# A change to a kernel

A Trainium2 kernel in raw Bass. Each change is traced through the code before it is run; then its result is given, and at the end why.

## The inputs

From the reference program:

~~~python
D_MODEL = 1024
BATCH = 1
SEQ = 256
DEPTH = 2
HEAD_DIM = 64
A_HEADS = 8
B_HEADS = 4
C_HEADS = 4
A_WIDTH = A_HEADS * HEAD_DIM
B_WIDTH = B_HEADS * HEAD_DIM
C_WIDTH = C_HEADS * HEAD_DIM
MIX_WIDTH = A_WIDTH + B_WIDTH + C_WIDTH
MOBA_BLOCK = 256
MOBA_TOPK = 3
MOBA_QCHUNK = 128
RET_CHUNK = 256
MLSTM_CHUNK = 128
PAD_MULT = 256
CONV_K = 4
RMS_EPS = 1e-6
HEAD_NORM_EPS = 1e-5
ROPE_BASE = 10000.0
SPLIT_SIZES = [A_WIDTH] * 4 + [B_WIDTH] * 4 + [C_WIDTH] * 5 + [C_HEADS, C_HEADS]
N_IN = sum(SPLIT_SIZES)
DEPTH_2 = 1
GRID_W = 64
D_MIX = D_MODEL
N_Q_HEADS = 8
N_KV_HEADS = 2
GQA_GROUP = N_Q_HEADS // N_KV_HEADS
ATTN_W = N_Q_HEADS * HEAD_DIM
KV_W = N_KV_HEADS * HEAD_DIM
LRU_W = D_MIX - ATTN_W
LRU_BLOCKS = 8
LRU_BW = LRU_W // LRU_BLOCKS
LRU_C = 8.0
CONV_W = 4
CONV_PAD_L = 2
ROPE_THETA = 10000.0
ROPE_HALF = HEAD_DIM // 2
Q_BLOCK = 128
N_EXPERTS = 32
TOP_K = 4
D_FF = D_MODEL
SWIGLU_ALPHA = 1.702
SWIGLU_LIMIT = 7.0
MOE_BLOCK = 256
NORM_EPS = 1e-5
def setup_inputs(seed=0):
    out = dict(first_inputs(seed))
    for name, value in second_inputs(seed + 1).items():
        if name != "x":
            out[name + "_2"] = value
    return out
def setup_inputs(seed=0):
    import zlib
    import numpy as np
    out = dict(_drawn_inputs(seed))
    spreads = {}
    factors = {'b_gate_2': 8.0, 'b_up_2': 24.172, 'b_down_2': 8.0}
    for name, (base, spread) in spreads.items():
        noise = np.random.default_rng([zlib.crc32(name.encode()), seed]).standard_normal(out[name].shape)
        drawn = base * np.exp(spread * noise) if base else spread * noise
        out[name] = __import__('jax').numpy.asarray(drawn.astype(out[name].dtype))
    for name, factor in factors.items():
        out[name] = (out[name] * factor).astype(out[name].dtype)
    return out
~~~

## The kernel

This version passes the check below. Parts that the changes do not touch are left out, as marked.

~~~python
from contextlib import ExitStack
import numpy as np
import concourse.bass as bass
from concourse import mybir
F32 = mybir.dt.float32
I32 = mybir.dt.int32
U32 = mybir.dt.uint32
ALU = mybir.AluOpType
ACT = mybir.ActivationFunctionType
AX = mybir.AxisListType.X
P = 128
D = 1024
S = 256
TC = S // P
KC = D // P
HD = 64
DEPTH = 2
# ... lines 18 to 21 left out
E = 32
# ... lines 23 to 25 left out
QD = D // Q
SLOTS = 6
SLOT = 4096
CAUSAL = 3 * P
LRU_C, SWIGLU_ALPHA, SWIGLU_LIMIT = 8.0, 1.702, 7.0
RMS_EPS, HEAD_EPS, NORM_EPS = 1e-6, 1e-5, 1e-5
SCALE = HD ** -0.5
IN_GROUPS = [(4096, 264), (3072, 512), (0, 512), (512, 512), (3584, 512),
# ... lines 34 to 36 left out
BLOCK2_TURNS = 6
GATE_UP_LOADS = [(w, h) for h in range(2) for w in ("w_gate_2", "w_up_2")]
DOWN_LOADS = [("w_down_2", h) for h in range(2)]
EXPERT_TURNS = len(GATE_UP_LOADS) + len(DOWN_LOADS)
TR_L, PJ_L, SC_L = 16, 18, 27
ARG_L, RES_L, POW_L = 8, 10, 4
# ... lines 43 to 48 stand in the diff
BIAS_ROUND = 4
MAX_BLOCKS = 64
PACK_DOWNS, PACK_COUNT = 64, 512
TABLE = MAX_BLOCKS + S // T
FIRST_EXPERTS = 2
N_ROWS1 = 28
# ... lines 55 to 122 left out
def build(nc, ins, out):
    consts_at = ins["consts_at"]
    ctx = ExitStack()
    with ctx:
        def sb(name, shape, dt=F32):
            return ctx.enter_context(nc.sbuf_tensor(name, shape, dt))
        def sem(name):
            return ctx.enter_context(nc.semaphore(name))
        ring = sb("ring", [P, SLOTS + 2, SLOT])
        def before(slot, at, shape):
            n = int(np.prod(shape))
            a = ring[:, SLOTS + slot, at:at + n]
# ... lines 135 to 141 left out
        x_mem = sb("x_mem", [P, TC * D + 6 * CAUSAL + 8 * S + C_HEADS * CAUSAL])
        x_mem5, mem34 = x_mem[:, 0:TC * D + 6 * CAUSAL], x_mem[:, TC * D + 6 * CAUSAL:]
        x = x_mem5[:, 0:TC * D].rearrange("p (c d) -> p c d", c=TC)
        xn = sb("xn", [P, TC, D])
# ... lines 146 to 151 left out
        roww = sb("roww", [P, D])
        qkw = sb("qkw", [P, 2, HD])
        brout = sb("brout", [P, E])
        small = sb("small", [P, 256])
# ... lines 156 to 160 left out
        mem5 = x_mem5[:, TC * D:]
# ... lines 162 to 178 left out
        xn_flat = xn[:, :, :].rearrange("p c d -> p (c d)")
# ... lines 180 to 201 left out
        neg2, sum2, half_b = small[:, 80:88], small[:, 88:96], small[:, 192:208]
# ... lines 203 to 206 left out
        def lam(i):
            return small[:, 136 + 8 * i:144 + 8 * i]
# ... lines 209 to 228 left out
        quarter = [slice(T * q, T * (q + 1)) for q in range(Q)]
        stacked = piece(E)
        w2q = const[:, free_at + 2 * D + S:free_at + 2 * D + 2 * S]
        logitsT = mem1[:, 6 * QD:7 * QD]
        same = in_use[:, 128:128 + TC * TOPK * E].rearrange("p (c k e) -> p c k e", c=TC, k=TOPK)
        gatesT = mem4[0:E, D:D + S]
        placeT = mem4[0:E, D + S:D + 2 * S]
        bias, bdown = const[0:2 * E, free_at:free_at + D], const[2 * E:3 * E, free_at:free_at + D]
        gates_down = const[2 * E:3 * E, free_at + D:free_at + D + S]
# ... lines 238 to 240 left out
        u_sb, tanh_g = (const[0:2 * T, free_at + D + 512 * i:free_at + D + 512 * (i + 1)] for i in range(2))
# ... lines 242 to 250 left out
        weight_slot = [ring[:, n, :] for n in range(8)] + [x_mem5[:, 0:SLOT]]
        assert len(weight_slot) == RING
# ... lines 253 to 259 left out
        x_in, consts_in = [sem(f"x_in{c}") for c in range(TC)], sem("consts_in")
        rows_in = sem("rows_in")
        ident_in = sem("ident_in")
        params_in, roww_in = sem("params_in"), sem("roww_in")
        w_in_slot = [sem(f"w_in_slot{i}") for i in range(SLOTS + 2)]
        expert_in = [sem(f"expert_in{i}") for i in range(RING)]
        half_used, down_used = sem("half_used"), sem("down_used")
        banks_clear = sem("banks_clear")
        load_begun = sem("load_begun")
        x_ready, xh_ready, sq_ready = sem("x_ready"), sem("xh_ready"), sem("sq_ready")
        xn_ready = sem("xn_ready")
        xw_ready = sem("xw_ready")
        tr_ready, tr_used = sem("tr_ready"), sem("tr_used")
        pj_ready, pj_used = sem("pj_ready"), sem("pj_used")
        sc_ready, sc_used = sem("sc_ready"), sem("sc_used")
        out_ready = sem("out_ready")
        act_arg, act_res = sem("act_arg"), sem("act_res")
        pow_arg, pow_res = sem("pow_arg"), sem("pow_res")
        probs_ready = sem("probs_ready")
        decay_ready, decay_squared = sem("decay_ready"), sem("decay_squared")
        qkC_ready, rotB_ready = sem("qkC_ready"), sem("rotB_ready")
        yC_ready, yB_ready = sem("yC_ready"), sem("yB_ready")
        fills = sem("fills")
        dve_step = sem("dve_step")
        xc_ready, lru_w_in, lru_w_zero = sem("xc_ready"), sem("lru_w_in"), sem("lru_w_zero")
        qk_ready, lru_ready, y2_ready = sem("qk_ready"), sem("lru_ready"), sem("y2_ready")
        bias_in, bdown_in, wr_in = sem("bias_in"), sem("bdown_in"), sem("wr_in")
        mask_ready, gates_ready, count_ready = sem("mask_ready"), sem("gates_ready"), sem("count_ready")
        tables_ready, first_ready = sem("tables_ready"), sem("first_ready")
        x_used, bias_added, counts_0 = sem("x_used"), sem("bias_added"), sem("counts_0")
        spread_ready, at_spot_ready, earlier_ready = sem("spread_ready"), sem("at_spot_ready"), sem("earlier_ready")
# ... lines 291 to 296 stand in the diff
        class Steps:
            def __init__(self, eng, s, base=0):
                self.eng, self.s, self.base, self.n = eng, s, base, 0
            def go(self, i):
                i.then_inc(self.s, 1)
                self.n += 1
# ... lines 303 to 308 left out
        def param(dst, src):
            param_loads.append((dst, src))
# ... lines 311 to 315 left out
        for name, key, pat in (("norm1_g_2", "norm1", "(c p) -> c p"), ("conv_w_2", "conv_w", "t (c p) -> (t c) p"),
# ... lines 317 to 320 left out
            src = ins[name][0].rearrange(pat, p=P)
            param(rows[COL2[key]:COL2[key] + src.shape[0], :], src)
# ... lines 323 to 331 left out
        def _(sp):
            sp.dma_start(x[:, 0, :], ins["x"][0, 0:P, :]).then_inc(x_in[0], 16)
            sp.dma_start(const[:, 0:2 * P], ins["consts"][:, 0:2 * P]).then_inc(ident_in, 16)
            def load(slot, dst, src):
                sp.dma_start(dst, src).then_inc(w_in_slot[slot], 16)
            def load_cols(slot, w, c0, n):
                load(slot, ring[:, slot, 0:KC * n].rearrange("p (k n) -> p k n", n=n),
                     w[:, c0:c0 + n].rearrange("(k p) n -> p k n", p=P))
            def slot_free(turn, l):
                if turn >= SLOTS:
                    sp.wait_ge(pj_ready, l * PJ_L + (PJ_0 + 2 * (turn - SLOTS + 1)))
                elif turn in (3, 4):
                    sp.wait_ge(out_ready, l * OUT_L + (OUT_0 - 4 + turn))
                else:
                    sp.wait_ge(pj_ready, l * PJ_L + [1, 3, 5, 0, 0, 1][turn])
                sp.sem_inc(load_begun, 1)
            for l in range(DEPTH):
                w_in, w_out = ins["w_in"][l], ins["w_out"][l]
                for turn in range(LAYER_TURNS - 1):
# ... lines 351 to 355 left out
                    if l == 0 and turn == 2:
                        sp.dma_start(const[:, 2 * P:], ins["consts"][:, 2 * P:]).then_inc(consts_in, 16)
                    if l == 0 and turn == 3:
                        for dst, src in param_loads:
                            sp.dma_start(dst, src).then_inc(params_in, 16)
                        sp.dma_start(gb_all[:, :, :], ins["gate_bias"].rearrange("l (g h) -> h l g", g=2),
                                     allow_slow_non_contiguous=True).then_inc(params_in, 16)
            for turn in range(BLOCK2_TURNS):
                slot_free(turn, DEPTH)
                if turn < len(IN2_GROUPS):
                    load_cols(turn, ins["w_in_2"][0], *IN2_GROUPS[turn])
                else:
                    load_cols(turn, ins["w_out_2"][0], 512 * (turn - len(IN2_GROUPS)), 512)
# ... lines 369 to 375 stand in the diff
                if n >= E * EXPERT_TURNS - 2:
                    return E - 1, n - E * EXPERT_TURNS + EXPERT_TURNS
                e, at = divmod(n - 4, EXPERT_TURNS)
                return (e + 1, at) if at < 4 else (e, at)
            def free_before_experts(n):
                if n < 4:
                    sp.wait_ge(pj_ready, PJ_0 + DEPTH * PJ_L + [4, 4, 6, 16][n])
                elif n < 6:
                    sp.wait_ge(out_ready, OUT_0 + OUT_L * DEPTH + n)
                elif n == 6:
                    sp.wait_ge(x_ready, 2 * DEPTH + 6)
                elif n == 7:
                    sp.wait_ge(logitsT_ready, 2)
                else:
                    sp.wait_ge(xn_ready, 2 * DEPTH + 3)
                    sp.wait_ge(x_used, 1)
            for n in range(RING):
                free_before_experts(n)
                sp.sem_inc(load_begun, 1)
                e, at = load_of(n)
                load_turn(slice(e, e + 1), at, n)
            def reload(one, first_n, turns):
                through, expert = {}, {}
                for n in range(first_n, first_n + turns):
                    e, at = load_of(n)
                    if e not in through:
                        through[e] = sp.value_load(n_through[0:1, one(e)], min_val=1, max_val=MAX_BLOCKS - 1)
                    if at < 2:
                        sp.wait_ge(half_used, through[e])
                    elif at < 4:
                        sp.wait_ge(ex["g"], through[e])
                    elif at == 4:
                        sp.wait_ge(down_used, through[e])
                    else:
                        sp.wait_ge(ex["y"], through[e] + 1)
                    sp.sem_inc(load_begun, 1)
                    spot, at = load_of(n + RING)
                    if n + RING < 4 + EXPERT_TURNS * (FIRST_EXPERTS - 1):
                        load_turn(slice(spot, spot + 1), at, n + RING)
                        continue
                    if spot not in expert:
                        expert[spot] = sp.value_load(expert_at[0:1, one(spot)], min_val=0, max_val=E - 1)
                    load_turn(bass.ds(expert[spot], 1), at, n + RING)
            static = lambda e: slice(e, e + 1)
            round_turns = RING_EXPERTS * EXPERT_TURNS
            rounds, rest = divmod(E * EXPERT_TURNS - RING - 4, round_turns)
            sp.wait_ge(count_ready, 5)
            reload(static, 0, 4)
# ... lines 424 to 434 stand in the diff
                pool.dma_start(dst, src).then_inc(s, 16)
            pool.memset(vC[:, :, :, HD:HD + 1], 1.0).then_inc(fills, 1)
            minus_half = small[:, 224:256]
            pool.memset(minus_half, -0.5).then_inc(fills, 1)
            load(wr[:, :, :], ins["w_router_2"][0].rearrange("(k p) n -> p k n", p=P), wr_in)
            load(roww[:, :], ins["final_norm_w"].partition_broadcast(P), roww_in)
            pow_count = [0]
            def power(at, n):
                pow_count[0] += 1
                pool.wait_ge(pow_arg, pow_count[0])
                pool.tensor_tensor(small[:, 32 + at:32 + at + n], small[:, at:at + n], minus_half[:, 0:n],
                                   ALU.pow).then_inc(pow_res, 1)
            def power2(n):
                power(0, n)
            pool.wait_ge(fills, 2)
            for l in range(DEPTH):
                for c in range(TC):
                    power(c, 1)
                for h in range(2):
                    power(0, 8)
            pool.wait_ge(sc_ready, DEPTH * SC_L)
            pool.memset(lru_w[:, :, :], 0.0).then_inc(lru_w_zero, 1)
            for c in range(TC):
                power(2 * c, 2)
            pool.wait_ge(x_ready, 2 * DEPTH + 4)
            load(roww[:, :], ins["norm2_g_2"][0].partition_broadcast(P), roww_in)
            power2(20)
# ... lines 462 to 465 left out
            power2(4)
            power2(2)
# ... lines 468 to 470 left out
            pool.wait_ge(xn_ready, 2 * DEPTH + 3)
            load(roww[:, :], ins["final_g_2"].partition_broadcast(P), roww_in)
            def next_hidden(j):
                at = pool.value_load(hid_at[0:1, bass.ds(j + 1, 1)], min_val=0, max_val=(HIDDEN - 1) * QD)
                pool.wait_ge(ex["ht_out"], j + 3)
                pool.wait_ge(ex["y"], j + 1)
                pool.tensor_copy(hT_sb, hT_all[:, bass.ds(at, QD)]).then_inc(ex["hs"], 1)
            pool.wait_ge(count_ready, 5)
# ... lines 479 to 485 stand in the diff
            act.dma_start(x[:, 1, :], ins["x"][0, P:2 * P, :]).then_inc(x_in[1], 16)
            for dst, src in row_loads:
                act.dma_start(dst, src).then_inc(rows_in, 16)
            act.wait_ge(fills, 2)
            A(small[:, 255:256], small[:, 224:225], ACT.Square)
            def half_square(src, c, h, unread, at):
                part = slice(512 * h, 512 * (h + 1))
                return A(unread[:, c, part], src[:, c, part], ACT.Square, scale=D ** -0.5,
                         accum_out=small[:, at + 2 * c + h:at + 2 * c + h + 1])
            for l in range(DEPTH):
# ... lines 496 to 504 left out
                def softmax_exp(pair):
                    arg(5 + pair)
                    for h in (2 * pair, 2 * pair + 1):
                        for j, (a, b) in enumerate(((0, P), (P, CAUSAL))):
                            n = 2 * (h % 4) + j
                            i = A(prob[:, h % 4, a:b], prob[:, h % 4, a:b], ACT.Exp, bias=small[:, 96 + n:97 + n],
                                  accum_out=small[:, 104 + n:105 + n])
                    result(i)
                for c in range(TC):
                    if l:
                        act.wait_ge(xh_ready, 2 * (l - 1) + c + 1)
                    else:
                        act.wait_ge(x_ready, c + 1)
                    half_square(x, c, 0, xn, 64)
                    act.wait_ge(x_ready, 2 * l + c + 1)
                    half_square(x, c, 1, xn, 64).then_inc(sq_ready, 1)
                for c in range(TC):
                    b = unit(c)
                    A(cg[:, c, :], b[:, 0:264], ACT.Copy)
                    used(A(eC[:, c, 256:512], b[:, 0:256], ACT.Tanh, scale=0.5))
                for c in range(2):
                    b = unit(2 + c)
                    used(A(rawC[:, 2 * c:2 * c + 2, 3:3 + S], b[:, :].rearrange("p (c s) -> p c s", c=2), ACT.Copy))
# ... lines 528 to 531 left out
                for c in range(2):
                    b = unit(4 + c)
                    used(A(qkA[:, 2 * c:2 * c + 2, :], b[:, :].rearrange("p (c s) -> p c s", c=2), ACT.Copy, scale=SCALE))
                    if c == 0:
                        arg(3)
                        result(A(eg[:, :, :], qkC[:, :, :], ACT.Tanh, scale=0.5))
                arg(4)
                result(A(rw[:, 1, :], rw[:, 2, :], ACT.Exp, scale=-1.0))
                for c in range(2):
                    b = unit(6 + c)
                    used(A(qkA[:, 4 + 2 * c:6 + 2 * c, :], b[:, :].rearrange("p (c s) -> p c s", c=2), ACT.Copy))
                for pair in range(2):
                    act.wait_ge(sc_used, l * SC_L + (pair + 1))
                    w = wC[:, 2 * pair:2 * pair + 2, :]
                    result(A(w, w, ACT.Exp, scale=-1.0))
                for c in range(TC):
                    b = unit(8 + c)
                    A(vC[:, c, :, 0:HD], b[:, 0:256].rearrange("p (h d) -> p h d", d=HD), ACT.Copy)
                    used(A(eC[:, c, 0:256], b[:, 256:512], ACT.Tanh, scale=0.5))
                softmax_exp(0)
                for c in range(TC):
                    b = unit(10 + c)
                    used(A(vA[:, c, :], b[:, :], ACT.Copy))
                softmax_exp(1)
                act.wait_ge(qkC_ready, l + 1)
                for c in range(2):
                    b = unit(12 + c)[:, :].rearrange("p (c s) -> p c s", c=2)
                    A(agT[:, 2 * c:2 * c + 2, :], b, ACT.Copy)
                    used(A(eg[:, 2 * c:2 * c + 2, :], b, ACT.Tanh, scale=0.5))
                softmax_exp(2)
                for c in range(2):
                    b = unit(14 + c)
                    used(A(rawB[:, 2 * c:2 * c + 2, :], b[:, :].rearrange("p (c s) -> p c s", c=2), ACT.Copy))
                softmax_exp(3)
                for c in range(TC):
                    b = unit(16 + c)
                    A(vgB[:, c, :], b[:, :], ACT.Copy)
                    used(A(eB[:, c, :], b[:, 256:512], ACT.Tanh, scale=0.5))
# ... lines 570 to 579 left out
            for c in range(TC):
# ... lines 581 to 583 left out
                half_square(xn, c, 0, unread[1], 68)
                act.wait_ge(x_ready, 2 * DEPTH + c + 1)
                half_square(x, c, 1, unread[0], 64)
                act.wait_ge(xw_ready, 2 * c + 2)
                half_square(xn, c, 1, unread[1], 68).then_inc(sq_ready, 1)
            act.wait_ge(lru_w_zero, 1)
            for g, name in enumerate(("lru_wa_2", "lru_wi_2")):
# ... lines 591 to 598 left out
            for c in range(TC):
                b = unit2(c)
                A(qk[:, c, 8:10, :], b[:, 0:P].rearrange("p (g d) -> p g d", d=HD), ACT.Copy)
                used2(A(v2[:, c, :], b[:, P:2 * P], ACT.Copy))
            for c in range(2):
                b = unit2(2 + c)
                used2(A(lraw[:, 2 * c:2 * c + 2, 2:2 + S], b[:, :].rearrange("p (c s) -> p c s", c=2), ACT.Copy))
            for c in range(TC):
                b = unit2(4 + c)
                used2(A(qk[:, c, 0:8, :].rearrange("p (j g) d -> p g j d", g=2),
                        b[:, :].rearrange("p (g j d) -> p g j d", g=2, d=HD), ACT.Copy))
            for d in range(2):
                for g in range(2):
                    for h in range(2):
                        b = unit2(6 + 4 * d + 2 * g + h)
                        for j in range(2):
                            c = 2 * h + j
                            i = A(gate[d][g][:, c, :], b[:, S * j:S * (j + 1)], ACT.Tanh, scale=0.5,
# ... lines 617 to 623 left out
            def exponentials(pair):
                act.wait_ge(act_arg, DEPTH * ARG_L + SCORES_ARG[pair])
                for j in range(2):
                    for c in range(TC):
                        n = 2 * j + c
                        i = A(p2[:, 2 * (pair % 2) + j, S * c:S * (c + 1)], score_banks(pair)[j][:, S * c:S * (c + 1)], ACT.Exp,
                              scale=SCALE, bias=neg2[:, 4 * (pair % 2) + n:4 * (pair % 2) + n + 1],
# ... lines 631 to 646 left out
            for d in range(2):
                act.wait_ge(act_arg, DEPTH * ARG_L + ONE_MINUS_ARG[d])
                A(gate[d][0][:, :, :], gate[d][0][:, :, :], ACT.Sqrt, scale=-1.0).then_inc(act_res, 1)
            for n, (dst, src) in enumerate(((sqA, ao), (sqL, gate[0][0]))):
                act.wait_ge(act_arg, DEPTH * ARG_L + 11 + n)
                A(dst[:, :, :], src[:, :, :], ACT.Square).then_inc(act_res, 1)
            n_arg[0] = DEPTH * ARG_L + 12
            act.wait_ge(roww_in, 32)
            for q in range(Q):
                w2 = roww[quarter[q], :].rearrange("k (h p b c) -> k h b p c", h=2, b=2, c=2)[:, q // 2, q % 2, :, :]
                A(w2q[quarter[q], :].rearrange("k (p c) -> k p c", c=2), w2, ACT.Copy).then_inc(w2q_ready, 1)
            for c in range(TC):
                act.wait_ge(x_ready, 2 * DEPTH + 5 + c)
                i = A(xn[:, c, :], x[:, c, :], ACT.Square, accum_out=small[:, 64 + c:65 + c])
                i.then_inc(act_res, 1)
                if c == 0:
                    act.wait_ge(rows0_turned, 1)
                    A(hT[:, 0:4, 0:P], PJ[0][:, :].rearrange("p (k s) -> p k s", k=4), ACT.Copy).then_inc(hT0_ready, 1)
            A(expL[:, 0, 0:1], ones[:, 0:1], ACT.Exp).then_inc(exp_ready, 1)
            act.wait_ge(pow_res, DEPTH * POW_L + 5)
            for c in range(TC):
                i = A(xn[:, c, :], x[:, c, :], ACT.Copy, scale=small[:, 32 + c:33 + c])
            i.then_inc(xn_ready, 1)
# ... lines 670 to 676 left out
            A(xT, UB[:, 0:QD], ACT.Copy).then_inc(ex["xt_out"], 1)
            act.wait_ge(count_ready, 5)
            def turned_hidden(j, src=HTB):
                at = act.value_load(hid_at[0:1, bass.ds(j, 1)], min_val=0, max_val=(HIDDEN - 1) * QD)
                act.wait_ge(ex["ht"], j + 1)
                A(hT_all[:, bass.ds(at, QD)], src, ACT.Copy).then_inc(ex["ht_out"], 1)
            def gate_up(j):
                act.wait_ge(ex["g"], j + 1)
                act.wait_ge(ex["h"], j + 1)
                A(u_sb, UB[2 * T:4 * T, :], ACT.Copy).then_inc(ex["uc"], 1)
                act.wait_ge(ex["ht"], j + 1)
                A(xT, XTB, ACT.Copy).then_inc(ex["xt_out"], 1)
                turned_hidden(j)
                act.wait_ge(ex["gc"], j + 1)
                A(tanh_g, g_sb, ACT.Tanh, scale=SWIGLU_ALPHA / 2).then_inc(ex["eg"], 1)
            blocks = act.value_load(n_total[0:1, 0:1], min_val=E, max_val=MAX_BLOCKS - 1)
            with act.Fori(0, blocks) as j:
                gate_up(j)
# ... lines 695 to 713 stand in the diff
            tp = nc.tensor.transpose
            def arrived(slot, n):
                pe.wait_ge(w_in_slot[slot], n * 16)
            def slot_cols(slot, n):
                return ring[:, slot, 0:KC * n].rearrange("p (k n) -> p k n", n=n)
            def project_T(b, w, c, n=2):
# ... lines 720 to 738 left out
            def turn_chunk(banks, c):
                for n in range(2):
                    b = banks(2 * c + n)
                    for k in range(4):
                        i = tp(b[:, P * k:P * (k + 1)], xn[:, c, P * (4 * n + k):P * (4 * n + k + 1)], ident)
                    i.then_inc(tr_ready, 1)
            for l in range(DEPTH):
# ... lines 746 to 756 left out
                def group(g, kind, parts=(0, 1)):
                    slot, n = g % SLOTS, IN_GROUPS[g][1]
                    arrived(slot, l * in_loads[slot] + (g // SLOTS + 1))
                    w = slot_cols(slot, n)
# ... lines 761 to 781 left out
                def a_out(pair):
                    b = sc([14, 17, 24, 25][pair])
                    pe.wait_ge(tr_used, l * TR_L + [9, 11, 13, 16][pair])
                    for kc in range(2):
                        for j in range(2):
                            h = 2 * pair + j
                            src = probT[:, j, 0:S] if kc == 0 else probT[:, j, S:CAUSAL]
                            i = mm(b[HD * j:HD * (j + 1), P * kc:S], vA[:, kc, HD * h:HD * (h + 1)], src,
                                   start=(kc == 0), stop=(kc == 1), skip_group_check=True)
                    i.then_inc(sc_ready, 1)
                pe.wait_ge(xn_ready, 2 * l + 1)
# ... lines 793 to 798 left out
                pe.wait_ge(xn_ready, 2 * l + 2)
# ... lines 800 to 823 left out
                for g, row in enumerate((7, 1)):
# ... lines 825 to 834 left out
                slot, n = 5 % SLOTS, IN_GROUPS[5][1]
                arrived(slot, l * in_loads[slot] + 1)
                b, w = pj(10), slot_cols(slot, n)
# ... lines 838 to 845 left out
                for c in range(TC):
                    b = sc(8 + c)
                    for h in range(C_HEADS):
                        o = b[:, (HD + 1) * h:(HD + 1) * (h + 1)]
                        lhs = [wC[:, h, 0:P]] if c == 0 else [wC[:, h, P:S], wC[:, h, S:CAUSAL]]
                        for s, w in enumerate(lhs):
# ... lines 852 to 904 left out
                for c in range(TC):
                    for h in range(B_HEADS):
                        o = b[:, 256 * c + HD * h:256 * c + HD * (h + 1)]
                        lhs = [sB[:, h, 0:P]] if c == 0 else [sB[:, h, P:S], sB[:, h, S:CAUSAL]]
                        for s, w in enumerate(lhs):
# ... lines 910 to 943 left out
            def group2(g, kind, u, parts=(0, 1)):
                slot, n = g, IN2_GROUPS[g][1]
                arrived(slot, DEPTH * in_loads[slot] + 1)
                w = slot_cols(slot, n)
# ... lines 948 to 951 left out
            pe.wait_ge(xn_ready, 2 * DEPTH + 1)
# ... lines 953 to 958 left out
            pe.wait_ge(xn_ready, 2 * DEPTH + 2)
# ... lines 960 to 987 left out
            for chunks in ((4,), (0, 1), (2, 3)):
                b = tr2()
                for n, ch in enumerate(chunks):
# ... lines 991 to 1016 left out
            def attn_rows(ks, first, chunks=range(TC)):
                pe.wait_ge(y2_ready, 1 if first else 2)
                for c in chunks:
                    for n, k in enumerate(ks):
# ... lines 1021 to 1062 left out
            cols_of = [slice(QD * q, QD * (q + 1)) for q in range(Q)]
# ... lines 1064 to 1067 left out
            def gather(dst):
                for c in range(TC):
                    for q in range(Q):
                        i = mm(pairs_of(dst[quarter[q], 0:QD]), sel[:, c, :], contracted(xn[:, c, :], q), start=(c == 0),
                               stop=(c == TC - 1), skip_group_check=True)
                return i
            def turn_tokens2(dst, src):
                for c in range(2):
                    i = tp(dst[:, P * c:P * (c + 1)], src[:, P * c:P * (c + 1)], ident)
                return i
            def gate_up_bank(q):
                return (GB if q < 2 else UB)[quarter[q], :]
            def gate_up_product(gate, up, h, chunks):
                w = [a.rearrange("p (c n) -> p c n", c=4) for a in (gate, up)]
                for c in chunks:
                    at = P * (c % 2) + T * (2 * h + c // 2)
                    for q in range(Q):
# ... lines 1085 to 1093 stand in the diff
                               stop=(h == 1 and c == 3), skip_group_check=True)
                return i
            def biases():
                for q in range(Q):
                    of = slice(E * (q // 2), E * (q // 2 + 1))
                    i = mm(gate_up_bank(q), bsel[of, :], bias[of, 512 * (q % 2):512 * (q % 2 + 1)], start=True, stop=False,
                           skip_group_check=True)
                i.then_inc(ex["bias"], 1)
            def add_up(turn):
                for q in range(Q):
                    c = (q + turn) % 2
                    half = slice(QD * (q % 2), QD * (q % 2 + 1))
# ... lines 1106 to 1108 left out
            def turn_rows(c):
                pe.wait_ge(x_ready, 2 * DEPTH + 5 + c)
# ... lines 1111 to 1161 left out
            pe.wait_ge(xn_ready, 2 * DEPTH + 3)
# ... lines 1163 to 1193 left out
            for n, src in enumerate((placeT, gatesT)):
                for c in range(TC):
                    o = TABLE * (2 * n + c)
                    i = mm(b[:, o:o + TABLE], src[:, P * c:P * (c + 1)], of_expert[0:E, :], start=True, stop=True,
# ... lines 1198 to 1207 left out
            def gate_up(downs, j, weights):
                pe.wait_ge(ex["xt_out"], j + 1)
                gate_up_product(weights(0), weights(1), 0, range(4)).then_inc(half_used, 1)
# ... lines 1211 to 1213 left out
                gate_up_product(weights(2), weights(3), 1, range(4)).then_inc(ex["g"], 1)
                pe.wait_ge(ex["y_out"], downs + 1)
                pe.wait_ge(ex["xs_out"], j + 2)
                pe.wait_ge(ex["ht_out"], j + 1)
                pe.wait_ge(ex["h"], j + 1)
                turn_tokens2(XTB, xs_sb)
                turn_hidden().then_inc(ex["ht"], 1)
                pe.wait_ge(ex["bsel"], j + 2)
                pe.wait_ge(ex["gc"], j + 1)
# ... lines 1223 to 1229 stand in the diff
                for c in range(TC):
                    i = tp(XGB[:, P * c:P * (c + 1)], selg[:, c, :], ident)
                i.then_inc(ex["gt"], 1)
                pe.wait_ge(ex["y_out"], j + 1)
                pe.sem_inc(banks_clear, 1)
                add_up(0).then_inc(ex["sum"], 1)
                pe.wait_ge(ex["xt_out"], last + 1)
                pe.wait_ge(ex["ht_out"], last + 1)
                pe.wait_ge(ex["hs"], j + 1)
# ... lines 1239 to 1245 stand in the diff
                pe.wait_ge(expert_in[n % RING], (rounds * (RING_EXPERTS * EXPERT_TURNS // RING) + (n // RING + 1)) * 16)
                return weight_slot[n % RING]
            def gate_up_then_down(e, one, at, rounds):
                of_e = table(packed, one(e), 0, PACK_COUNT * (S // T) - 1)
                before_e = of_e & (PACK_DOWNS - 1)
                downs = ((of_e >> 6) & (S // T - 1)) + 1
                count = (of_e >> 9) + 1
                weights = lambda t: arrived_load(4 + EXPERT_TURNS * at + t, rounds)
                first = before_e + downs
                with pe.Fori(0, count) as b:
                    gate_up(before_e, first + b, weights)
                with pe.Fori(0, downs) as b:
                    down(first + count, before_e + b, weights)
                return first, count
            static = lambda e: slice(e, e + 1)
            with pe.Fori(0, expert_0) as b:
                gate_up(0, b, arrived_load)
# ... lines 1263 to 1279 left out
                    gate_up_then_down(turn * RING_EXPERTS + at + 1, lambda e: bass.ds(e, 1), at, turn)
            for at in range(rest):
                last, count = gate_up_then_down(rounds * RING_EXPERTS + at + 1, static, at, rounds)
            blocks = last + count
            pe.wait_ge(ex["bias"], blocks + 1)
            pe.wait_ge(ex["xt_out"], blocks + 1)
            pe.wait_ge(ex["ht_out"], blocks + 1)
# ... lines 1287 to 1294 stand in the diff
            pe.wait_ge(ex["sum"], blocks + 1)
            add_up(1).then_inc(ex["out"], 1)
        @block.vector
        def _(v):
            tt, ts, stt = v.tensor_tensor, v.tensor_scalar, v.scalar_tensor_tensor
            def bc(a, n):
                return a.unsqueeze(2).to_broadcast([a.shape[0], a.shape[1], n])
            for c in range(TC):
                v.wait_ge(x_in[c], 16)
                v.sem_inc(x_ready, 1)
            st = Steps(v, dve_step)
            n_sq, n_pow, n_tr = [0], [0], [1]
            def powered(i):
                i.then_inc(pow_arg, 1)
                n_pow[0] += 1
                v.wait_ge(pow_res, n_pow[0])
# ... lines 1311 to 1316 left out
            def mean_square(c):
                n_sq[0] += 1
                v.wait_ge(sq_ready, n_sq[0])
                stt(out=small[:, c:c + 1], in0=small[:, 64 + 2 * c:65 + 2 * c], scalar=RMS_EPS,
                    in1=small[:, 65 + 2 * c:66 + 2 * c], op0=ALU.add, op1=ALU.add).then_inc(pow_arg, 1)
            def normalised(c):
                n_pow[0] += 1
                v.wait_ge(pow_res, n_pow[0])
                ts(xn[:, c, :], x[:, c, :], small[:, 32 + c:33 + c], None, ALU.mult).then_inc(xn_ready, 1)
# ... lines 1326 to 1341 left out
            for l in range(DEPTH):
# ... lines 1343 to 1356 left out
                def gated(out, tanh, z):
                    return stt(out=out, in0=tanh, scalar=1.0, in1=z, op0=ALU.add, op1=ALU.mult)
                def head_norm(w, gate, ready):
                    s = small[:, 128:136]
# ... lines 1361 to 1366 left out
                    ts(small[:, 0:8], s, 1.0 / HD, HEAD_EPS, ALU.mult, ALU.add).then_inc(pow_arg, 1)
                    st.do(tt(flat, flat, w.unsqueeze(1).to_broadcast([P, TC, 256]), ALU.mult))
                    st.do(tt(flat, flat, gate, ALU.mult))
                    n_pow[0] += 1
                    v.wait_ge(pow_res, n_pow[0])
                    stt(out=yBC, in0=yBC, scalar=0.5, in1=bc(small[:, 32:40], HD), op0=ALU.mult,
# ... lines 1373 to 1387 left out
                for j in range(4):
                    for c in range(4):
# ... lines 1390 to 1392 left out
                        else:
                            i = stt(out=qkC[:, c, :], in0=rawC[:, c, j:j + S], scalar=w(j, c), in1=qkC[:, c, :],
# ... lines 1395 to 1410 left out
                st.do(stt(out=rw[:, 5, :], in0=rw[:, 1, :], scalar=0.0, in1=rw[:, 5, :], op0=ALU.min, op1=ALU.subtract))
# ... lines 1412 to 1417 left out
                acol, emcol = small[:, 80:88], small[:, 88:96]
                b = tr(5)
                tr_done(v.tensor_copy(small[:, 80:96], b[:, 0:16]))
# ... lines 1421 to 1433 left out
                blocks = wC.rearrange("p h (j n) -> p h j n", j=3)[:, :, 0:3:2, :]
                tri = K("tri").unsqueeze(1).unsqueeze(1).to_broadcast([P, C_HEADS, 2, P])
                v.wait_ge(consts_in, 16)
                st.do(tt(blocks, blocks, tri, ALU.mult))
                v.wait_ge(pj_used, l * PJ_L + 2)
                st.go(gated(cg[:, :, 0:256], eC[:, :, 256:512], cg[:, :, 0:256]))
                for h in range(C_HEADS):
                    b = sc(2 + h)
                    sc_done(stt(out=wC[:, h, :], in0=b[:, 0:CAUSAL], scalar=SCALE / 4, in1=wC[:, h, :],
                                op0=ALU.mult, op1=ALU.mult))
                def a_softmax(pair):
                    neg = small[:, 96 + 4 * (pair % 2):100 + 4 * (pair % 2)]
                    for j in range(2):
                        h = 2 * pair + j
                        b = sc([6, 10, 12, 15][pair] + j)
                        sc_done(stt(out=prob[:, h % 4, :], in0=K("dist"), scalar=-(2.0 ** (-8.0 * (h + 1) / A_HEADS)),
# ... lines 1450 to 1455 left out
                def a_normalise(pair):
                    result(8 + pair)
                    s = small[:, 104 + 4 * (pair % 2):108 + 4 * (pair % 2)]
# ... lines 1459 to 1471 left out
                def a_gate(pair):
                    b = sc([14, 17, 24, 25][pair])
                    sc_done(stt(out=agT[:, pair, :], in0=b[:, 0:S], scalar=0.5, in1=agT[:, pair, :], op0=ALU.mult,
# ... lines 1475 to 1477 left out
                den, rden = small[:, 112:120], small[:, 120:128]
# ... lines 1479 to 1482 left out
                st.do(stt(out=rden, in0=den, scalar=-1.0, in1=den, op0=ALU.mult, op1=ALU.max))
# ... lines 1484 to 1538 left out
                def add(c, h):
                    part = slice(512 * h, 512 * (h + 1))
                    v.wait_ge(out_ready, l * OUT_L + (OUT_0 + 2 * c + h + 1))
                    tt(x[:, c, part], x[:, c, part], PJ[2 * c + h][:, :], ALU.add).then_inc(x_ready if h else xh_ready, 1)
# ... lines 1543 to 1558 left out
            def add_weighted(c, h):
                part = slice(512 * h, 512 * (h + 1))
                add(c, h)
                v.wait_ge(x_ready if h else xh_ready, 2 * (DEPTH + h - 1) + c + 1)
                tt(xn[:, c, part], x[:, c, part], roww[:, part], ALU.mult).then_inc(xw_ready, 1)
            def mean_squares(c):
                n_sq[0] += 1
                v.wait_ge(sq_ready, n_sq[0])
                sq, sqw = (small[:, at + 2 * c:at + 2 * c + 2] for at in (64, 68))
# ... lines 1568 to 1570 left out
                stt(out=argw, in0=arg, scalar=NORM_EPS, in1=argw, op0=ALU.mult, op1=ALU.add).then_inc(pow_arg, 1)
            def normalised_twice(c):
                n_pow[0] += 1
                v.wait_ge(pow_res, n_pow[0])
                ts(xn[:, c, :], xn[:, c, :], small[:, 33 + 2 * c:34 + 2 * c], None, ALU.mult).then_inc(xn_ready, 1)
# ... lines 1576 to 1600 left out
            for c in range(TC):
                i = stt(out=x[:, c, :], in0=x[:, c, :], scalar=small[:, 32 + 2 * c:33 + 2 * c], in1=roww[:, :], op0=ALU.mult,
                        op1=ALU.mult)
                i.then_inc(x_ready, 1)
# ... lines 1605 to 1631 left out
            for c in range(TC):
# ... lines 1633 to 1636 left out
                if c:
                    ts(small[:, 0:20], small[:, 0:20], 1.0 / HD, 1e-6, ALU.mult, ALU.add).then_inc(pow_arg, 1)
# ... lines 1639 to 1654 left out
            v.wait_ge(pow_res, n_pow[0])
# ... lines 1656 to 1674 left out
            def one_minus_a2(d):
                t = gate[d][0][:, :, :]
                v.wait_ge(decay_squared, d + 1)
                arg2(stt(out=t, in0=decay_sq[d][:, :, :], scalar=1.0, in1=t, op0=ALU.add, op1=ALU.mult))
            def recurrence(d):
                act_done(ROOT_RES[d])
                st.do(stt(out=gate[d][1][:, :, :], in0=gate[d][1][:, :, :], scalar=0.5, in1=gate[d][0][:, :, :],
# ... lines 1682 to 1687 left out
            def weighted(src, key, chunks, first, ready):
                for n, c in enumerate(chunks):
                    i = ts(yT[:, first + c, :], src[:, c, :], col(key, c), None, ALU.mult)
# ... lines 1691 to 1730 left out
            weighted(ao, "attn_g", (0, 2), 0, y2_ready)
# ... lines 1732 to 1747 left out
            weighted(ao, "attn_g", (1, 3), 0, y2_ready)
# ... lines 1749 to 1756 left out
            weighted(lru, "lru_g", range(LC), 4, lru_ready)
            b = tr2()
            powered(ts(small[:, 0:4], b[:, 0:4], 1.0 / LRU, NORM_EPS, ALU.mult, ALU.add))
            v.sem_inc(tr_used, 1)
            def add_rows(bank, n, at, last=False):
                c, part = n // 2, slice(512 * (n % 2), 512 * (n % 2 + 1))
                i = stt(out=x[:, c, part], in0=bank[:, :], scalar=small[:, at + c:at + c + 1], in1=x[:, c, part], op0=ALU.mult,
                        op1=ALU.add)
                i.then_inc(x_ready, 1) if last else st.go(i)
            for c in range(TC):
# ... lines 1767 to 1770 left out
                for n in (2 * c, 2 * c + 1):
                    v.wait_ge(out_ready, OUT_0 + OUT_L * DEPTH + 2 + n)
                    add_rows(LB[n], n, 34, last=n % 2)
            v.wait_ge(x_ready, 2 * DEPTH + 6)
# ... lines 1775 to 1788 left out
            ts(small[:, 0:2], small[:, 64:66], 1.0 / D, NORM_EPS, ALU.mult, ALU.add).then_inc(pow_arg, 1)
# ... lines 1790 to 1799 left out
            n_pow[0] += 1
            v.wait_ge(pow_res, n_pow[0])
            v.wait_ge(out_ready, OUT_0 + OUT_L * DEPTH + 7)
            for c in range(TC):
                st.go(stt(out=logits[:, c, :], in0=PJ[0][:, 2 * P + E * c:2 * P + E * (c + 1)], scalar=small[:, 32 + c:33 + c],
# ... lines 1805 to 1822 left out
            st.do(stt(out=place, in0=PJ[0][:, 0:2 * E].rearrange("p (c e) -> p c e", c=2), scalar=1.0, in1=mask,
# ... lines 1824 to 1837 left out
            blocks = K("iota64")
            st.do(stt(out=spot_terms, in0=blocks[0:2 * E, 0:E], scalar=rank, in1=K("spot_of_rank")[0:2 * E, :], op0=ALU.is_equal,
# ... lines 1840 to 1842 left out
            ts(at_spot, blocks[0:E, 0:E], spot[0:E, :], None, ALU.is_equal).then_inc(at_spot_ready, 1)
# ... lines 1844 to 1860 left out
            st.go(ts(of_expert, blocks[0:2 * E, :], block_0, None, ALU.is_ge))
            b = tr2()
            st.do(ts(placeT, b[0:E, 0:S], slot_0[0:E, :], None, ALU.add))
            stt(out=of_expert, in0=blocks[0:2 * E, :], scalar=block_1, in1=of_expert, op0=ALU.is_lt, op1=ALU.mult).then_inc(tables_ready, 1)
# ... lines 1865 to 1874 left out
            st.do(stt(out=slot_at, in0=blocks.unsqueeze(1).to_broadcast([P, TC, TABLE]), scalar=-float(T),
# ... lines 1876 to 1886 left out
            st.do(stt(out=packed_low[:, 1:E], in0=nblk[:, 0:E - 1], scalar=float(PACK_DOWNS - 1), in1=ncum[:, 0:E - 1],
# ... lines 1888 to 1897 left out
            def gate_up(j, step):
# ... lines 1899 to 1913 left out
                st2.do(stt(out=u_sb, in0=u_sb, scalar=1.0, in1=g_sb, op0=ALU.add, op1=ALU.mult))
                v.wait_ge(ex["eg"], j + 1)
                v.wait_ge(ex["ht"], j + 1)
                stt(out=chunked(h_sb), in0=natural(tanh_g), scalar=1.0, in1=natural(u_sb), op0=ALU.add,
                    op1=ALU.mult).then_inc(ex["h"], 1)
                assert st2.n == A_STEPS, f"A_STEPS = {st2.n}"
            def down(j):
                v.wait_ge(ex["gt"], j + 1)
                v.wait_ge(ex["added"], j + 1)
                v.tensor_copy(gT, XGB[:, 0:S]).then_inc(ex["gt_out"], 1)
                for c in range(TC):
                    i = ts(selg[:, c, :], iota, slot_at[:, c, bass.ds(j + 1, 1)], slot_gate[:, c, bass.ds(j + 1, 1)], ALU.is_equal,
                           ALU.mult)
                    i.then_inc(ex["selg"], 1)
                v.wait_ge(ex["y"], j + 2)
                v.tensor_copy(y_sb, YB[:, 0:QD]).then_inc(ex["y_out"], 1)
# ... lines 1930 to 1932 left out
            count = number(n_blocks, slice(0, 1), 1, S // T)
            with v.Fori(0, count) as b:
                gate_up(b, b * A_STEPS + st_main)
            with v.Fori(1, E) as e:
# ... lines 1937 to 1941 left out
                    gate_up(first + b, first * A_STEPS + b * A_STEPS + st_main)
                with v.Fori(0, downs) as b:
                    down(before_e + b)
            first = number(n_first, slice(E - 1, E), 0, MAX_BLOCKS - 2)
            count = number(n_blocks, slice(E - 1, E), 1, S // T)
            with v.Fori(0, count) as b:
# ... lines 1948 to 1965 stand in the diff
        'w_gate_2', 'b_gate_2', 'w_up_2', 'b_up_2', 'w_down_2', 'b_down_2', 'final_g_2']
def kernel(**inputs):
    import concourse.bacc as _bacc
    from concourse.bass_utils import run_bass_kernel_spmd as _run
    nc = _bacc.Bacc("TRN2", target_bir_lowering=False, num_devices=1)
    arrays, args = {}, {}
# ... lines 1972 to 1977 left out
    out = nc.dram_tensor("out_0_dram", (1, S, D), F32, kind="ExternalOutput").ap()
# ... lines 1979 to 1981 left out
~~~

## The check

Each version is built for the chip and then run in the instruction-level simulator with its race detector on. The run must end, and the outputs must be finite and agree with the reference within bounds. A version can fail by a data race, a semaphore race, a deadlock, NaN or inf, wrong values, a read of memory that it has not written, or a refusal by the build. The simulator fills memory that was never written with NaN and refuses most reads of bytes that still belong to an earlier tile.

## Change 1, to the kernel above

~~~diff
--- before.py
+++ after.py
@@ -43,6 +43,7 @@
 OUT_L = 4
 PJ_0, OUT_0 = 5, 2
 A_STEPS = 3
+LAST_LOAD = E * EXPERT_TURNS - 1
 HIDDEN = 2 * (S // T) - 1
 RING = 9
 RING_EXPERTS = 3
@@ -291,6 +292,7 @@
         rows0_turned, hT0_ready, w2q_ready, stacked_ready = (sem(n) for n in ("rows0_turned", "hT0_ready", "w2q_ready", "stacked_ready"))
         logitsT_ready, logitsT_out, exp_ready, zeroed = (sem(n) for n in ("logitsT_ready", "logitsT_out", "exp_ready", "zeroed"))
         out_done = sem("out_done")
+        last_in = [sem(f"last_in{c}") for c in range(4)]
         ex = {n: sem("ex_" + n) for n in
               ("sel", "xs", "xs_out", "xt", "xt_out", "g", "uc", "gc", "eg", "h", "ht", "ht_out", "hs", "y", "y_out", "sum", "added",
                "selg", "gt", "gt_out", "bsel", "bias", "out", "weighted")}
@@ -369,7 +371,12 @@
             def load_turn(e, at, n):
                 name, h = (GATE_UP_LOADS + DOWN_LOADS)[at]
                 src = ins[name][0, e, 512 * h:512 * (h + 1), :]
-                sp.dma_start(weight_slot[n % RING], src.rearrange("a (p c) n -> p (a c n)", p=P)).then_inc(expert_in[n % RING], 16)
+                if n < LAST_LOAD:
+                    sp.dma_start(weight_slot[n % RING], src.rearrange("a (p c) n -> p (a c n)", p=P)).then_inc(expert_in[n % RING], 16)
+                    return
+                rows_of = src.rearrange("a (p c) n -> p a c n", p=P)
+                for c in range(4):
+                    sp.dma_start(weight_slot[n % RING][:, D * c:D * (c + 1)], rows_of[:, 0, c, :]).then_inc(last_in[c], 16)
             def load_of(n):
                 if n < 4:
                     return 0, n
@@ -424,11 +431,11 @@
             with sp.Fori(0, rounds) as turn:
                 reload(lambda e: bass.ds(turn * RING_EXPERTS + e, 1), 4, round_turns)
             reload(static, 4 + rounds * round_turns, rest)
-            for h in range(2):
+            for n, (c, h) in enumerate(((1, 0), (1, 1), (0, 1))):
                 part = slice(512 * h, 512 * (h + 1))
-                sp.wait_ge(xn_ready, 2 * DEPTH + 3 + h + 1)
-                sp.dma_start(out[0, P:2 * P, part], xn[:, 1, part]).then_inc(out_done, 16)
-            sp.wait_ge(out_done, 16 * 3)
+                sp.wait_ge(xn_ready, 2 * DEPTH + 3 + n + 1)
+                sp.dma_start(out[0, P * c:P * (c + 1), part], xn[:, c, part]).then_inc(out_done, 16)
+            sp.wait_ge(out_done, 16 * 4)
         @block.gpsimd
         def _(pool):
             def load(dst, src, s):
@@ -479,7 +486,8 @@
             blocks = pool.value_load(n_total[0:1, 0:1], min_val=E, max_val=MAX_BLOCKS - 1)
             with pool.Fori(0, blocks) as j:
                 next_hidden(j)
-            power2(2)
+            for c in (1, 0):
+                power(c, 1)
         @block.scalar
         def _(act):
             A = nc.scalar.activation
@@ -695,19 +703,15 @@
             turned_hidden(blocks, LAST_HTB)
             unread = ring[:, 0, 0:2 * D].rearrange("p (n d) -> p n d", n=4)
             act.wait_ge(ex["out"], 1)
-            for n in range(4):
-                if n == 2:
+            for n in (2, 3, 0, 1):
+                if n == 0:
                     act.wait_ge(ex["weighted"], 2)
                 i = A(unread[:, n, :], OUT[n][:, :], ACT.Square, scale=D ** -0.5, accum_out=small[:, 64 + n:65 + n])
                 i.then_inc(act_res, 1)
-            act.wait_ge(ex["weighted"], 4)
-            act.wait_ge(pow_res, DEPTH * POW_L + 6)
-            for h in range(2):
-                part = slice(512 * h, 512 * (h + 1))
-                i = A(xn[:, 0, part], xn[:, 0, part], ACT.Copy, scale=small[:, 32:33])
-            i.then_inc(x_ready, 1)
+            act.wait_ge(pow_res, DEPTH * POW_L + 7)
+            A(xn[:, 0, 0:512], xn[:, 0, 0:512], ACT.Copy, scale=small[:, 32:33]).then_inc(x_ready, 1)
             act.wait_ge(x_ready, 2 * DEPTH + 7)
-            act.dma_start(out[0, 0:P, :], xn[:, 0, :]).then_inc(out_done, 16)
+            act.dma_start(out[0, 0:P, 0:512], xn[:, 0, 0:512]).then_inc(out_done, 16)
         @block.tensor
         def _(pe):
             mm = nc.tensor.matmul
@@ -1085,9 +1089,11 @@
                         i = mm(gate_up_bank(q), xT[:, at:at + T], w[q // 2][:, c, 512 * (q % 2):512 * (q % 2 + 1)],
                                start=False, stop=(h == 1 and c == 3), skip_group_check=True)
                 return i
-            def down_product(slot, h):
+            def down_product(slot, h, pieces=None):
                 w = slot.rearrange("p (c n) -> p c n", c=4)
                 for c in range(4):
+                    if pieces:
+                        pieces(c)
                     at = 2 * T * c + T * h
                     for q in range(Q):
                         i = mm(YB[quarter[q], 0:QD], hT_sb[:, at:at + T], w[:, c, cols_of[q]], start=(h == 0 and c == 0),
@@ -1223,7 +1229,7 @@
                 pe.wait_ge(ex["uc"], j + 1)
                 pe.sem_inc(banks_clear, 1)
                 biases()
-            def down(last, j, weights):
+            def down(last, j, weights, pieces=None):
                 pe.wait_ge(ex["selg"], j * TC + TC)
                 pe.wait_ge(ex["xs_out"], last + 1)
                 pe.wait_ge(ex["gt_out"], j + 1)
@@ -1239,7 +1245,7 @@
                 down_product(weights(4), 0).then_inc(down_used, 1)
                 pe.wait_ge(ex["sum"], j + 1)
                 add_up(1).then_inc(ex["added"], 1)
-                down_product(weights(5), 1).then_inc(ex["y"], 1)
+                down_product(weight_slot[LAST_LOAD % RING] if pieces else weights(5), 1, pieces).then_inc(ex["y"], 1)
             def table(t, one, low, high):
                 return pe.value_load(t[0:1, one], min_val=low, max_val=high)
             def arrived_load(n, rounds=0):
@@ -1287,8 +1293,10 @@
             pe.wait_ge(ex["h"], blocks + 1)
             pe.sem_inc(banks_clear, 1)
             turn_hidden(LAST_HTB).then_inc(ex["ht"], 1)
+            def arrived_piece(c):
+                pe.wait_ge(last_in[c], 16)
             with pe.Fori(0, count) as b:
-                down(blocks, last + b, lambda t: arrived_load(E * EXPERT_TURNS - EXPERT_TURNS + t))
+                down(blocks, last + b, lambda t: arrived_load(E * EXPERT_TURNS - EXPERT_TURNS + t), arrived_piece)
             pe.wait_ge(ex["y_out"], blocks + 1)
             pe.wait_ge(ex["gt_out"], blocks + 1)
             add_up(0).then_inc(ex["sum"], 1)
@@ -1948,18 +1956,28 @@
                 down(first + b)
             v.wait_ge(roww_in, 48)
             v.wait_ge(ex["out"], 1)
-            for n in (2, 3, 0, 1):
-                if n == 0:
+            def final_mean(c):
+                stt(out=small[:, c:c + 1], in0=small[:, 64 + 2 * c:65 + 2 * c], scalar=NORM_EPS, in1=small[:, 65 + 2 * c:66 + 2 * c],
+                    op0=ALU.add, op1=ALU.add).then_inc(pow_arg, 1)
+            def scaled(c, h):
+                part = slice(512 * h, 512 * (h + 1))
+                ts(xn[:, c, part], xn[:, c, part], small[:, 32 + c:33 + c], None, ALU.mult).then_inc(xn_ready, 1)
+            for n in range(4):
+                if n == 2:
                     act_done(17)
+                    final_mean(1)
                 c, part = n // 2, slice(512 * (n % 2), 512 * (n % 2 + 1))
                 tt(xn[:, c, part], OUT[n][:, :], roww[:, part], ALU.mult).then_inc(ex["weighted"], 1)
             act_done(19)
-            powered(stt(out=small[:, 0:2], in0=small[:, 64:68:2], scalar=NORM_EPS, in1=small[:, 65:69:2], op0=ALU.add,
-                        op1=ALU.add))
+            final_mean(0)
             v.wait_ge(ex["weighted"], 4)
-            for h in range(2):
-                part = slice(512 * h, 512 * (h + 1))
-                ts(xn[:, 1, part], xn[:, 1, part], small[:, 33:34], None, ALU.mult).then_inc(xn_ready, 1)
+            n_pow[0] += 1
+            v.wait_ge(pow_res, n_pow[0])
+            scaled(1, 0)
+            scaled(1, 1)
+            n_pow[0] += 1
+            v.wait_ge(pow_res, n_pow[0])
+            scaled(0, 1)
 _INS = ['x', 'norm_w', 'w_in', 'conv_w', 'conv_b', 'gate_bias', 'ret_norm_w', 'mlstm_norm_w', 'w_out', 'final_norm_w',
         'norm1_g_2', 'w_in_2', 'q_norm_g_2', 'k_norm_g_2', 'conv_w_2', 'conv_b_2', 'lru_wa_2', 'lru_ba_2', 'lru_wi_2',
         'lru_bi_2', 'lru_lam_2', 'attn_out_g_2', 'lru_out_g_2', 'w_out_2', 'norm2_g_2', 'w_router_2', 'b_router_2',
~~~

### Trace

1. Hunks in order.
- `LAST_LOAD = E * EXPERT_TURNS - 1` = 191.
- `last_in`: four new semaphores.
- `load_turn`: load 191 becomes four DMAs into columns `D * c:D * (c + 1)` of `weight_slot[191 % 9]`, each on its own `last_in[c]`.
- SP tail: three half-row stores of `xn` instead of two; `out_done` wait 64 instead of 48.
- Pool tail: `power2(2)` becomes `power(1, 1)`, `power(0, 1)`.
- Act tail: squares in order 2, 3, 0, 1; only half 0 of chunk 0 is scaled and stored; `ex["weighted"]` wait for 4 gone; `pow_res` +7.
- PE `down_product`/`down`: optional `pieces` wait before each c; the final loop passes `arrived_piece`.
- Vector tail: products in order 0..3, two `final_mean`, three `scaled`.

2. Does the split catch exactly the last load? `rounds, rest = divmod(192 - 9 - 4, 18)` = (9, 17). The rolled reload has Python n = 4..21, so n + RING is at most 30. The static one starts at 4 + 162 = 166 and runs to 182, so n + RING = 175..191. Only 191 meets the new branch, outside the hardware loop. `load_of(191)` gives (31, 5), second half of `w_down_2`. The spot's `expert[31]` was already read for 184.

3. Are slot and layout right? 191 % 9 = 2. `"a (p c) n -> p a c n"` with 512 rows gives [128, 1, 4, 1024], and `rows_of[:, 0, c, :]` is [128, 1024] of rows 4p + c. The old flat order `(a c n)` put that chunk at columns 1024c, the new destination. The reader's `"p (c n) -> p c n"` takes the same chunk, and it uses `weight_slot[LAST_LOAD % RING]`. Layout agrees.

4. Is slot 2 free? Its previous content is load 182: divmod(178, 6) = (29, 4), so SP waits `down_used` for expert 29 before issuing. All four DMAs follow that wait in SP's stream, and they write disjoint columns.

5. Does each piece arrive before it is read? PE calls `pieces(c)`, that is `pe.wait_ge(last_in[c], 16)`, before the matmuls of chunk c. The Trainium skill, on DMA semaphores, says that two DMAs in flight sharing a semaphore can satisfy a wait early; here each has its own, and 16 is its full count. On later trips of the Fori the value stays 16 and the wait passes.

6. Does the missing increment on `expert_in[2]` starve a wait? It now receives loads 2, 11, ..., 182: 21 increments. The only consumer of 191 was `weights(5)` in the last loop, which is skipped because `pieces` is truthy. `weights(4)` is load 190, slot 1, wait (21 + 1) * 16, and loads 1, 10, ..., 190 are 22. The earlier `gate_up_then_down` calls end at load 189, slot 0, still through `arrived_load`. No wait asks slot 2 for a 22nd load.

7. Can a wait inside the accumulation group into `YB` block anything? The DMAs depend only on expert 29's products, earlier in PE order. No cycle. The `start`/`stop` flags are unchanged, and no other matmul into `YB` comes between.

8. Vector and Act at the end, by hand. Both wait `ex["out"]` 1. Vector reads `OUT[0]`, `OUT[1]` (weighted 1, 2) while Act reads `OUT[2]`, `OUT[3]` (two `act_res`). Then Vector passes `act_done(17)` and touches 2, 3; Act passes `ex["weighted"]` 2 and touches 0, 1. Do they meet in a bank? It is the old exchange with the pairs swapped: the old code ran {0, 1} against {2, 3} concurrently, and each crossing is again gated by a wait on the other's second completion. The definition of `OUT` is left out, but the concurrent pair sets are identical. Neither engine waits on something behind its own wait, so the exchange ends.

9. Does `final_mean(1)` read finished sums? It reads `small[:, 66:67]` and `small[:, 67:68]`, the `accum_out` of n = 2 and 3, now Act's first two squares, covered by 17. `final_mean(0)` reads 64 and 65 after `act_done(19)`. Values: sum of two scaled squares plus NORM_EPS, as before.

10. Power counts. The layers give 8 calls, then two for c, then 20, 4 and 2 wide ones: 13 = DEPTH * POW_L + 5, agreeing with Act's earlier wait on +5. The new calls are 14 and 15. Pool's 14 is chunk 1, reading `small[:, 1:2]` and writing column 33; 15 is chunk 0, writing column 32. Vector raises `pow_arg` in the same order, (1) then (0). Vector's waits, n_pow 14 then 15, precede `scaled(1, ...)` and `scaled(0, 1)`. Act's +7 = 15 precedes its use of `small[:, 32:33]`. While Pool reads column 1, Vector may write column 0: disjoint bytes. The operands are one-column SBUF slices, legal for Pool, the same op as `power(c, 1)` in the layers.

11. Is column 33 overwritten too early, now that its power can run before `act_done(19)`? Its older readers are Vector's own logits step and Act's Copy into `xn`, both before `ex["out"]`; Pool starts from a `pow_arg` raised after act result 17. Ordered.

12. Is Act's removed wait for weighted 4 needed? Act now scales only `xn[:, 0, 0:512]`, product n = 0, the first `weighted` increment. Act waited for 2 before its squares of 0 and 1. Halves of chunk 1 and half 1 of chunk 0 belong to Vector, which has waited `ex["weighted"]` 4, so its same-engine read after write is fenced by a semaphore. That matters since the Trainium skill, under VectorE's DRAIN, says the flush does not make such a read safe. The concurrent writes of Act and Vector to `xn[:, 0, :]` are disjoint halves.

13. Stores. Vector raises `xn_ready` for (1, 0), (1, 1), (0, 1); SP waits 2 * DEPTH + 4, 5, 6 and stores in that same sequence. Act stores `out[0, 0:P, 0:512]` after `x_ready` 2 * DEPTH + 7, raised by its own Copy on top of the 2 * DEPTH + 6 reached earlier. Four quarters cover the output once each. `out_done` gets 3 + 1 DMAs, waited only at the total 64, so no partial count is misread.

14. Scratch and limits. `unread` is ring slot 0, last holding load 189, consumed before PE raises `ex["out"]`; the index order changes, not the region, and slot 2 is not touched. `roww_in` 48 still precedes the products. The printed semaphores come to roughly 110 plus four, under the 256 the Trainium skill gives per NeuronCore in its quick reference, of which some are reserved. No buffer grows.

15. Weighing. No fault found. The riskiest new access is PE's read of the four pieces of slot 2, closed by `pe.wait_ge(last_in[c], 16)` on a semaphore of one DMA. Next is the swapped PSUM order, closed by `act_done(17)` and `act.wait_ge(ex["weighted"], 2)`. What remains open is unseen helper lines. The forecast is a pass.

Verdict before the run: it passes the check (chance of passing: 92 in 100).

### Result

The version passed the check. It also gave the right result on a Trainium2 chip.

## Why change 1 passed

A near version failed with a semaphore race:

~~~text
SemaphoreRace: PE (I-4170) waits for semaphore $117 expert_in2 >= 352, which can be met by SP (I-609) (incremented it to 352) and also by SP (I-624) (incremented it to 400): on hardware the wait may pass after either.
~~~

From that version to this one:

~~~diff
--- before.py
+++ after.py
@@ -293,4 +293,5 @@
         logitsT_ready, logitsT_out, exp_ready, zeroed = (sem(n) for n in ("logitsT_ready", "logitsT_out", "exp_ready", "zeroed"))
         out_done = sem("out_done")
+        last_in = [sem(f"last_in{c}") for c in range(4)]
         ex = {n: sem("ex_" + n) for n in
               ("sel", "xs", "xs_out", "xt", "xt_out", "g", "uc", "gc", "eg", "h", "ht", "ht_out", "hs", "y", "y_out", "sum", "added",
@@ -376,5 +377,5 @@
                 rows_of = src.rearrange("a (p c) n -> p a c n", p=P)
                 for c in range(4):
-                    sp.dma_start(weight_slot[n % RING][:, D * c:D * (c + 1)], rows_of[:, 0, c, :]).then_inc(expert_in[n % RING], 16)
+                    sp.dma_start(weight_slot[n % RING][:, D * c:D * (c + 1)], rows_of[:, 0, c, :]).then_inc(last_in[c], 16)
             def load_of(n):
                 if n < 4:
@@ -1294,5 +1295,5 @@
             turn_hidden(LAST_HTB).then_inc(ex["ht"], 1)
             def arrived_piece(c):
-                pe.wait_ge(expert_in[LAST_LOAD % RING], (LAST_LOAD // RING + c + 1) * 16)
+                pe.wait_ge(last_in[c], 16)
             with pe.Fori(0, count) as b:
                 down(blocks, last + b, lambda t: arrived_load(E * EXPERT_TURNS - EXPERT_TURNS + t), arrived_piece)
~~~

The place most easily broken is the overlap of the last `w_down_2` half's four DMAs with PE's reads. SP issues them back to back with no wait between. `arrived_piece` waits `last_in[c]` for 16, and each `last_in[c]` is raised by one DMA only, so 16 means that piece has landed.

The near version put all four on `expert_in[LAST_LOAD % RING]`, slot 2. Loads 2, 11, ..., 182 had brought it to 21 * 16 = 336, so the waits were 352, 368, 384 and 400. The message reports the first: PE's `expert_in2 >= 352` can be met by SP I-609, which took it to 352, or by I-624, which took it to 400. The ids fit the first and last pieces, since 400 is 336 + 64.

The deciding rule is in the Trainium skill's DMA page: each DMA's 16 is made of separate completions, and DMAs in flight on one semaphore can fill each other's count, so a wait may pass before the earlier data has landed. The chip result of the near version is not run.

The older whole-slot loads may share `expert_in[n % RING]`, because each reload of a slot first waits for PE to finish with the previous load (`half_used`, `ex["g"]`, `down_used` or `ex["y"]`).

The trace in hindsight. The forecast was right. Step 5 decided it: it named the hazard of two DMAs in flight on one semaphore and closed it with one `last_in[c]` per piece, the very difference from the near version. Recounted: 21 loads on slot 2 up to 182, 22 on slot 1 up to 190, static reloads reaching 191, 15 power calls, `out_done` 64. Step 7 says too much with "depend only on expert 29's products": before load 191 SP's stream also waits for expert 30's gate and up products (`half_used` and `ex["g"]`, at n = 178 to 181). PE runs those before expert 29's `down` and so before the last loop, and the step's conclusion stands. Step 8 rested on the left-out definition of `OUT`. The simulator reports no conflict there, and the chip run gave the right result. Step 14's semaphore total was only rough, and the build accepted it.

To carry over. When one load is split into several DMAs that the consumer waits for piece by piece, check that no two pieces in flight raise the same semaphore, since a rising threshold on a shared one does not identify which piece has landed.
